# A change to a kernel

A Trainium2 kernel in raw Bass. Each change is traced through the code before it is run; then its result is given, and at the end why.

## The inputs

From the reference program:

~~~python
D_MODEL = 1024
BATCH = 1
SEQ = 1024
DEPTH = 1
N_MEM = 256
MLSTM_HEADS = 4
MLSTM_HEAD_DIM = D_MODEL // 8
SB_HEADS = 4
SB_HEAD_DIM = D_MODEL // 16
MEM_HEADS = 4
MEM_HEAD_DIM = D_MODEL // 16
D_MLSTM = MLSTM_HEADS * MLSTM_HEAD_DIM
D_SB = SB_HEADS * SB_HEAD_DIM
D_MEMX = MEM_HEADS * MEM_HEAD_DIM
D_MIX = D_MLSTM + D_SB + D_MEMX
CONV_WIDTH = 4
CHUNK = 128
Q_BLOCK = 128
EPS = 1e-6
SPLIT_SIZES = (D_MLSTM,) * 5 + (MLSTM_HEADS, MLSTM_HEADS) + (D_SB,) * 4 + (D_MEMX,) * 2
D_IN = sum(SPLIT_SIZES)
kernel_name = "hybrid_mlstm_stickbreak_memxattn_layer"
_drawn_inputs = setup_inputs
def setup_inputs(seed: int = 0) -> dict:
    key = jax.random.key(seed)
    ks = jax.random.split(key, 16)
    f32 = jnp.float32
    nrm = lambda k, s: jax.random.normal(k, s, f32)
    return {
        "x": nrm(ks[0], (BATCH, SEQ, D_MODEL)),
        "mem": nrm(ks[1], (BATCH, N_MEM, D_MODEL)),
        "g_pre": 1.0 + 0.05 * nrm(ks[2], (D_MODEL,)),
        "w_in": nrm(ks[3], (D_MODEL, D_IN)) * D_MODEL ** -0.5,
        "conv_w": nrm(ks[4], (CONV_WIDTH, 2 * D_MLSTM)) * CONV_WIDTH ** -0.5,
        "conv_b": 0.01 * nrm(ks[5], (2 * D_MLSTM,)),
        "i_bias": 0.1 * nrm(ks[6], (MLSTM_HEADS,)),
        "f_bias": jnp.linspace(3.0, 6.0, MLSTM_HEADS, dtype=f32) + 0.1 * nrm(ks[7], (MLSTM_HEADS,)),
        "g_mlstm_head": 1.0 + 0.05 * nrm(ks[8], (D_MLSTM,)),
        "g_sb_head": 1.0 + 0.05 * nrm(ks[9], (D_SB,)),
        "g_mem_head": 1.0 + 0.05 * nrm(ks[10], (D_MEMX,)),
        "g_mem": 1.0 + 0.05 * nrm(ks[11], (D_MODEL,)),
        "w_mem_kv": nrm(ks[12], (D_MODEL, 2 * D_MEMX)) * D_MODEL ** -0.5,
        "w_out": nrm(ks[13], (D_MIX, D_MODEL)) * D_MIX ** -0.5,
        "g_post": 1.0 + 0.05 * nrm(ks[14], (D_MODEL,)),
    }
def setup_inputs(seed=0):
    import zlib
    import numpy as np
    out = dict(_drawn_inputs(seed))
    spreads = {}
    factors = {'conv_b': 21.575,
     'i_bias': 200.0,
     'g_mlstm_head': 15.199,
     'g_sb_head': 4.649,
     'g_mem_head': 4.639,
     'g_mem': 3.259}
    for name, (base, spread) in spreads.items():
        noise = np.random.default_rng([zlib.crc32(name.encode()), seed]).standard_normal(out[name].shape)
        drawn = base * np.exp(spread * noise) if base else spread * noise
        out[name] = __import__('jax').numpy.asarray(drawn.astype(out[name].dtype))
    for name, factor in factors.items():
        out[name] = (out[name] * factor).astype(out[name].dtype)
    return out
~~~

## The kernel

This version passes the check below. Parts that the changes do not touch are left out, as marked.

~~~python
from contextlib import ExitStack
import concourse.bass as bass
from concourse import mybir
ALU = mybir.AluOpType
ACT = mybir.ActivationFunctionType
AX_X = mybir.AxisListType.X
F32 = mybir.dt.float32
F32R = mybir.dt.float32r
BF16 = mybir.dt.bfloat16
P = 128
S = 1024
D = 1024
KT = D // P
NT = S // P
HALF = 512
NM = 256
H = 4
DH = 128
DA = 64
# ... lines 20 to 25 left out
PT_CW, PT_CB, PT_GPRE, PT_GMEM, PT_GM, PT_GS, PT_GC, N_PT = 0, 32, 40, 48, 56, 60, 62, 64
T_KS, T_VS, T_ZS, T_SB, T_CONV, T_VM, T_OUT, T_END = 4, 8, 10, 12, 24, 32, 36, 44
G_KS, G_VS, G_ZS, G_SB, G_CONV, G_VM, G_END = 4, 12, 20, 24, 48, 64, 80
CR = 4
PARTS = 4
ROUNDS = NT // 2
def after(reg, k):
    return reg + (k + 1 + CR)
# ... lines 34 to 51 left out
def hybrid_layer(nc, x, mem, g_pre, w_in, conv_w, conv_b, i_bias, f_bias, g_mlstm_head, g_sb_head,
# ... lines 53 to 60 left out
    with ExitStack() as ctx:
        def sem(name):
            return ctx.enter_context(nc.semaphore(name))
# ... lines 64 to 70 left out
        def place(reg, name, shape, dt=F32):
            n = size[dt]
            for d in shape[1:]:
                n *= d
            t = nc.alloc_sbuf_tensor_at(name, shape, dt, offset=reg["at"])
            reg["at"] += -(-n // 64) * 64
            assert reg["at"] <= reg["end"], name
            return t
# ... lines 79 to 88 left out
        r_c = {"at": at["next"], "end": nc.sbuf_top}
# ... lines 90 to 92 left out
        yg = place(r_yg, "yg", [P, KT, S])
        xr = place(again(r_yg, b_yg), "xr", [P, NT, D])
        qkm = place(r_qk, "qkm", [P, KT, S])
        q = again(r_qk, b_qk)
        mt_hi = place(q, "mt_hi", [P, KT, NM], F32R)
        mt_lo = place(q, "mt_lo", [P, KT, NM], F32R)
        q = again(r_qk, b_qk)
# ... lines 100 to 105 stand in the diff
        gpost = place(q, "gpost", [P, D])
        sq_out = place(q, "sq_out", [P, D])
# ... lines 108 to 110 left out
        mraw = place(q, "mraw", [P, 2, D])
        q = again(r_vm, b_vm)
        row_a = place(q, "row_a", [H, NT, P])
        row_m = place(q, "row_m", [H, NT, P])
        row_b = place(q, "row_b", [H, NT, P])
        row_d = place(q, "row_d", [H, NT, P])
# ... lines 117 to 120 left out
        cb = place(q, "cb", [P, 2, S + 3])
        sg = place(q, "sg", [P, 2, S])
        wraw = place(r_w, "wraw", [P, KT, 264])
        whi = place(r_w, "whi", [P, KT, 264], F32R)
        wlo = place(r_w, "wlo", [P, KT, 264], F32R)
# ... lines 126 to 131 left out
        ts = place(q, "ts", [P, 2, HALF])
# ... lines 133 to 138 left out
        hnc = place(q, "hnc", [P, 2 * H, DA])
        qcz = place(q, "qcz", [P, H, P])
# ... lines 141 to 153 stand in the diff
        cst = place(q, "cst", [P, H, VW])
        hnm = place(q, "hnm", [P, 2, H, P])
        ident = place(r_c, "ident", [P, P])
# ... lines 157 to 160 left out
        pt = place(r_c, "pt", [P, N_PT])
        ifb = place(r_c, "ifb", [H, 2])
        gt = place(r_c, "gt", [P, NT, 2 * H])
        ks = place(r_c, "ks", [P, 2 * H])
        ones = place(r_c, "ones", [P, 1, 1])
        own = place(r_c, "own", [P, 2])
        epsc = place(r_c, "epsc", [P, 1])
# ... lines 168 to 170 left out
        bl_ = place(r_c, "bl", [H, NT])
# ... lines 172 to 174 left out
        cols = place(r_c, "cols", [P, 3, NT * H])
# ... lines 176 to 178 left out
        r8 = place(r_c, "r8", [P, 2 * H])
# ... lines 180 to 184 left out
        r4 = place(r_c, "r4", [P, H])
        ss4 = place(r_c, "ss4", [P, H])
        u4 = place(r_c, "u4", [P, H])
# ... lines 188 to 199 stand in the diff
        w_hi, w_lo = sem("w_hi"), sem("w_lo")
# ... lines 201 to 208 left out
        pj_free = [sem("pj_free0"), sem("pj_free1")]
# ... lines 210 to 212 left out
        ct_done, ct_free = sem("ct_done"), sem("ct_free")
        s_rows = sem("s_rows")
        s_dec = sem("s_dec")
        zs_sig, zs_gate = sem("zs_sig"), sem("zs_gate")
# ... lines 217 to 220 left out
        gs_ready, ts_free = sem("gs_ready"), sem("ts_free")
        cv_first, cv_sum, cv_sig, cv_out = sem("cv_first"), sem("cv_sum"), sem("cv_sig"), sem("cv_out")
# ... lines 223 to 225 left out
        yt_done, y_done = sem("yt_done"), sem("y_done")
# ... lines 227 to 230 left out
        sd_ready, kw_ready, n_done, kv_done = sem("sd_ready"), sem("kw_ready"), sem("n_done"), sem("kv_done")
# ... lines 232 to 242 stand in the diff
            "pe": (z_ready, t_ready, av_done, sc_done, pt2_done, oc_done, yt_done, st_done, kt_done, n_done,
                   kv_done, ym_done, yo_done),
# ... lines 245 to 253 left out
        class Chain:
# ... lines 255 to 260 left out
            def loop(self, it, per, first=0):
                self.n -= first * per
                self.it, self.per, self.base = it, per, self.n
            def end(self, end):
                assert self.n - self.base == self.per
                self.n, self.it = self.base + self.per * end, None
        block = ctx.enter_context(nc.Block())
        @block.sync
        def _(sp):
# ... lines 270 to 273 left out
            def raw(n, slot, src):
# ... lines 275 to 281 stand in the diff
                if n != CW * KT:
                    src = src.rearrange("(c p) -> c p", p=P)
                sp.dma_start(prow[row:row + n, :], src).then_inc(s_par, 16)
                row += n
            for i, src in enumerate((i_bias, f_bias)):
                sp.dma_start(ifb[:, i:i + 1], src.rearrange("(h o) -> h o", o=1)).then_inc(s_par, 16)
            for n in range(2):
                sp.dma_start(wraw[:, :, P * n:P * n + P], w_mem3[:, :, P * n:P * n + P]).then_inc(s_raw[n], 16)
# ... lines 290 to 330 left out
            sp.wait_ge(st_done, after(0, NT - 1))
            sp.wait_ge(k_staged, after(0, NT - 1))
            sp.wait_ge(q_scaled, after(0, NT - 1))
# ... lines 334 to 348 stand in the diff
            chain = Chain(pool, self_pool)
# ... lines 350 to 368 left out
            def low(n, slot, dst=None, col=None):
                pool.wait_ge(w_hi, n + 1)
                raw = wraw[:, :, P * slot:P * slot + P]
                if dst is None:
                    hi, lo = whi[:, :, P * slot:P * slot + P], wlo[:, :, P * slot:P * slot + P]
# ... lines 374 to 385 stand in the diff
                pool.wait_ge(pj_free[half], G_VS // 2)
            with pool.Fori(0, 2) as hp:
                for what, j, part in order:
                    if what == "scores" and j % 2 == 0:
                        i = j // 2
                        pool.wait_ge(z_ready, after(hp * 16, 2 * i - 3))
                        pool.tensor_tensor(qz[:, i % 2, :, :],
                                           qk_s[:, bass.ds(hp * S + i * P, P)].unsqueeze(1).broadcast_to([P, 2, P]),
                                           own[:, :].unsqueeze(2).broadcast_to([P, 2, P]), ALU.mult).then_inc(q_staged, 1)
                    if what == "proj" and j % 2 == 1 and part == PARTS - 1:
                        low(T_SB + hp * 6 + j // 2, (j // 2) % 2)
            with pool.Fori(0, 4) as it:
                for a in range(2):
                    low(T_CONV + it * 2 + a, a)
# ... lines 400 to 408 stand in the diff
                    c = pool.tensor_tensor(qcz[:, 2 * m:2 * m + 2, :],
                                           q_c[:, m, P * b:P * b + P].unsqueeze(1).broadcast_to([P, 2, P]),
# ... lines 411 to 421 stand in the diff
                pool.wait_ge(kt_done, after(c0, a - 2))
                pool.tensor_tensor(kst[:, b, :, :], qkm[:, H:2 * H, tok],
                                   ones[:, :, :].broadcast_to([P, H, P]), ALU.mult).then_inc(k_staged, 1)
                pool.wait_ge(s_nm[b], c0 * 8 + 16 * (a // 2 + 1))
                pool.tensor_tensor(dm[:, b, :, :], dm[:, b, :, :],
                                   maskd[:, :].unsqueeze(1).broadcast_to([P, H, P]), ALU.add).then_inc(nm_masked, 1)
# ... lines 428 to 434 left out
            with pool.Fori(0, ROUNDS - 1) as it:
                for a in range(2):
                    stage(it * 2, a + 2)
# ... lines 438 to 448 stand in the diff
            WEIGHTS_STAY = [(0, i, k) for k in range(KT) for i in range(2)] + [(1, 0, k) for k in range(KT)]
            WEIGHTS_MOVE = [(i, 0, k) for k in range(KT) for i in range(2)] + [(0, 1, k) for k in range(KT)]
            def product(dst, stat, move, passes, lo, first=0, end=3 * KT, before=None):
                for n in range(first, end):
                    i, j, k = passes[n]
                    if n == LOW and lo is not None:
                        pe.wait_ge(w_lo, lo)
# ... lines 456 to 461 left out
            def feature_group(slot, half, lo, part=None, b=None, before=None):
                size = 3 * KT // PARTS
                first, end = (0, 3 * KT) if part is None else (size * part, size * (part + 1))
# ... lines 465 to 582 left out
            def v_group(n):
                if n % NT == 0:
                    pe.wait_ge(w_hi, T_VM + 2 * (n // NT) + 2)
                pe.wait_ge(pj_free[n % 2], G_VM // 2 + n // 2)
                token_group(n % NT, n % 2, 256, T_VM + 2 * (n // NT) + 2).then_inc(pj_done, 1)
            def turn_out(b):
                pe.wait_ge(hn_ready, after(0, b))
                pe.wait_ge(y_done, after(0, b - 1))
                for m in range(4):
                    last = pe.transpose(bank(7, P, P * m), hnc[:, 2 * m:2 * m + 2, :].rearrange("p a b -> p (a b)"),
                                        ident[:, :])
                last.then_inc(yt_done, 1)
# ... lines 595 to 600 left out
                last.then_inc(sc_done, 1)
# ... lines 602 to 609 stand in the diff
                for m in range(2 * H):
                    last = pe.transpose(bank(4 + m // 4, P, P * (m % 4)), pc[:, m // 2, P * (m % 2):P * (m % 2) + P],
                                        ident[:, :])
# ... lines 613 to 619 stand in the diff
                for h in range(H):
# ... lines 621 to 624 left out
            for half in range(2):
                pe.wait_ge(pj_free[half], G_END // 2)
# ... lines 627 to 678 left out
            def output(reg, a, half):
                y = (y_first[0][:, :, :], y_first[1][:, :, :]) if a == 0 else (whi[:, :, P:2 * P], wlo[:, :, P:2 * P])
                return product(bank(2 * a + half), lambda i, k: y[i][:, k, :],
                               lambda j, k: htp[j][:, k, HALF * half:HALF * half + HALF], WEIGHTS_MOVE,
                               T_OUT + 4 * half + 4 if isinstance(reg, int) and reg == 0 else None)
# ... lines 684 to 687 left out
            pe.wait_ge(w_hi, T_END)
            output(0, 0, 1).then_inc(yo_done, 1)
            pe.wait_ge(y_lo, after(0, 1))
            pe.wait_ge(ygm_done, after(0, NT - 1))
            output(0, 1, 0)
            output(0, 1, 1).then_inc(yo_done, 1)
            with pe.Fori(1, ROUNDS) as it:
# ... lines 695 to 701 stand in the diff
            start(act, "act")
            chain = Chain(act, self_act)
            def func(dst, src, f, **kw):
                return act.activation(dst, src, f, **kw)
            act.preload_act_table_set("natural_log_exp_and_others")
            act.wait_ge(c_ready, 1)
            def high(n, slot, half_n, freed, col=None):
                act.wait_ge(s_raw[slot], half_n * 16 + 16)
# ... lines 710 to 722 stand in the diff
            act.wait_ge(pt_done, 1)
            func(pt[:, :], bank(7, N_PT), ACT.Copy).then_inc(pt_ready, 1)
            def split_high(n, dst, width, g):
                act.wait_ge(tr_done, n + 1)
                func(dst, bank(2 + n % 6, width), ACT.Copy, scale=g).then_inc(hi_done, 1)
            act.wait_ge(pt_ready, 1)
            for k in range(KT):
                split_high(k, mt_hi[:, k, :], NM, pt[:, PT_GMEM + k:PT_GMEM + k + 1])
# ... lines 731 to 751 stand in the diff
                     ).then_inc(pj_free[b], 1)
            sb_copy(G_KS, 0, 0, 0)
            x_high(1)
# ... lines 755 to 766 stand in the diff
            flat = lambda r: r[:, :, :].rearrange("h c t -> h (c t)")
            func(flat(row_a), ps[0:H, 2 * HALF:4 * HALF], ACT.Identity, bias=ifb[:, 0:1]).then_inc(row_act, 1)
            func(flat(row_m), ps[0:H, 4 * HALF:6 * HALF], ACT.Identity, bias=ifb[:, 1:2]).then_inc(row_act, 1)
            act.wait_ge(row_dve, 1)
            func(flat(row_b), flat(row_b), ACT.Exp, scale=-1.0).then_inc(row_act, 1)
# ... lines 772 to 794 stand in the diff
                          allow_slow_non_contiguous=True).then_inc(s_dec, 16)
            with act.Fori(0, 2) as hp:
                for what, j, part in order:
# ... lines 798 to 807 left out
                    if what == "proj" and part == PARTS - 1:
# ... lines 809 to 812 left out
                        if tile < 2:
                            func(ygf[:, bass.ds(hp * (2 * S) + (tile * S + half * HALF), HALF)], bank(half), ACT.Sigmoid
                                 ).then_inc(pj_free[half], 1)
                        elif tile < 4:
                            act.wait_ge(ts_free, after(hp * 4, j - 4 - 2))
                            func(ts[:, half, :], bank(half), ACT.Sigmoid).then_inc(gs_ready, 1)
                        elif tile == 4:
                            func(ygf[:, bass.ds(hp * S + (6 * S + half * HALF), HALF)], bank(half), ACT.Sigmoid
# ... lines 821 to 826 stand in the diff
                    m = it * 2 + a
                    for half in range(2):
                        act.wait_ge(pj_done, it * 4 + (G_CONV + 2 * a + half + 1))
# ... lines 830 to 841 stand in the diff
                    func(sg[:, a, :], qk, ACT.Sigmoid).then_inc(cv_sig, 1)
            act.preload_act_table_set("natural_log_exp_and_others")
            def probabilities(b):
                act.wait_ge(mx_ready, after(0, b))
                act.wait_ge(pt2_done, after(0, b - 1))
                for h in range(H):
                    c = func(pc[:, h, :], bank(2 + h // 2, NM, NM * (h % 2)), ACT.Exp, bias=nmx[:, h:h + 1],
                             scale=DA ** -0.5, accum_out=sums[:, h:h + 1])
# ... lines 850 to 857 left out
            for b in range(NT):
# ... lines 859 to 872 left out
                func(sqc[:, H:2 * H, :].rearrange("p h e -> p (h e)"), bank(6, H * DA), ACT.Square
                     ).then_inc(sqc_ready, 1)
# ... lines 875 to 881 stand in the diff
                for h in range(H):
                    c = func(dm[:, b, h, :], dm[:, b, h, :], ACT.Exp, bias=col(c0, 0, a, h))
# ... lines 884 to 930 left out
            def out_rms(it, a):
                act.wait_ge(yo_done, after(it * 2, a))
                chain(func(sq_out[:, :], ps[:, 2 * a * HALF:(2 * a + 2) * HALF], ACT.Square, accum_out=sso[:, a:a + 1]))
                chain(func(sso[:, a:a + 1], sso[:, a:a + 1], ACT.Ln, bias=epsc[:, :], scale=1.0 / D))
                act.wait_ge(on_ready, after(it * 2, a - 2))
                func(rso[:, a:a + 1], sso[:, a:a + 1], ACT.Exp, scale=-0.5).then_inc(rso_ready, 1)
            y_high(0, 1)
            act.wait_ge(s_gp, 16)
            with act.Fori(0, ROUNDS - 1) as it:
                chain.loop(it, 4)
                for a in range(2):
# ... lines 942 to 949 stand in the diff
            chain = Chain(dve, self_dve)
            def scale(i, src, t, at0):
                dve.wait_ge(rs_ready, i + 1)
                for k in range(2):
                    dve.tensor_scalar(src[:, t + k, :], src[:, t + k, :], rsx[:, at0 + k:at0 + k + 1], None,
                                      ALU.mult).then_inc(xn_ready, 1)
# ... lines 956 to 974 left out
            for n in range(2):
                dve.wait_ge(pj_done, n + 1)
                dve.tensor_copy(k_c[:, n, :], bank(n, NM)).then_inc(pj_free[n], 1)
            x_low(0)
            scale(3, xr, 4, 4)
            for n in range(2):
                dve.wait_ge(pj_done, n + 3)
# ... lines 982 to 987 stand in the diff
                dve.tensor_copy(v_s[:, tt, :], bank(tt % 2, 256)).then_inc(pj_free[tt % 2], 1)
            def raw_gate(n):
                a, half = n // 2, n % 2
                dve.wait_ge(pj_done, G_ZS + n + 1)
                dve.tensor_copy(yg[:, 4 + a, HALF * half:HALF * half + HALF], bank(half)).then_inc(pj_free[half], 1)
            raw_gate(0)
            step = Chain(dve, row_dve)
            flat = lambda r: r[:, :, :].rearrange("h c t -> h (c t)")
            dve.wait_ge(row_act, 2)
            step(dve.scalar_tensor_tensor(out=flat(row_b), in0=flat(row_m), scalar=-1.0, in1=flat(row_m),
# ... lines 998 to 1003 stand in the diff
                                          op0=ALU.min, op1=ALU.subtract))
# ... lines 1005 to 1014 stand in the diff
            step(dve.tensor_tensor(row_d[:, :, :], row_a[:, :, :], ml[:, :].unsqueeze(2).broadcast_to([H, NT, P]),
                                   ALU.subtract))
            step(dve.scalar_tensor_tensor(out=flat(row_b), in0=flat(row_b), scalar=-1.0, in1=flat(row_m),
                                          op0=ALU.mult, op1=ALU.subtract))
            step(dve.tensor_tensor(row_iw[:, :, :], mp[:, :].unsqueeze(2).broadcast_to([H, NT, P]), row_m[:, :, :],
# ... lines 1020 to 1031 stand in the diff
                def shares(j):
                    hh, n = j % 2, P * (j // 2 + 1)
# ... lines 1034 to 1060 left out
                for what, j, part in order:
# ... lines 1062 to 1073 left out
                    if what == "values" and (i < 4 or part == 1):
# ... lines 1075 to 1078 left out
                        dve.tensor_copy(os_[:, :, :, :].rearrange("p i h e -> p (i h e)")[
                            :, bass.ds(hp * (2 * DA) + (i * H * DA + hh * DA), DA)], bank(7, DA)).then_inc(o_ev, 1)
                    if what == "proj" and part == PARTS - 1:
                        if late is not None:
                            gates(late)
                        late = j
# ... lines 1085 to 1122 stand in the diff
                dve.wait_ge(oc_done, after(0, b - 1))
# ... lines 1124 to 1129 stand in the diff
                dve.tensor_tensor(u8[:, :], ss8[:, :], r8[:, :], ALU.mult).then_inc(ssc_ready, 1)
                dve.wait_ge(rsc_ready, after(0, b))
                chain(dve.tensor_tensor(cf8[:, :], l8[:, :], r8[:, :], ALU.mult))
                dve.wait_ge(yt_done, after(0, b - 1))
                dve.tensor_tensor(hnc[:, 0:H, :], os_[:, :, :, :].rearrange("p i h e -> p (i h) e")[
# ... lines 1135 to 1141 stand in the diff
            dve.wait_ge(s_dec, 16)
            def decayed_scores(c0, a):
# ... lines 1144 to 1179 left out
            def chunk_round(c0, first=False, final=False):
                for a in range(2):
# ... lines 1182 to 1185 left out
                    mean_squares(c0, a)
                    if not (first and a == 0):
# ... lines 1188 to 1193 stand in the diff
                chunk_round(it * 2)
            chain.end(ROUNDS - 1)
# ... lines 1196 to 1203 left out
            def out_norm(it, a):
                dve.wait_ge(rso_ready, after(it * 2, a))
                dve.wait_ge(s_out[a], it * 16 + 16)
                dve.scalar_tensor_tensor(out=ot[:, a, :], in0=ps[:, 2 * a * HALF:(2 * a + 2) * HALF],
                                         scalar=rso[:, a:a + 1], in1=gpost[:, :], op0=ALU.mult, op1=ALU.mult
                                         ).then_inc(on_ready, 1)
            y_low(0, 1)
            dve.wait_ge(s_gp, 16)
            with dve.Fori(0, ROUNDS - 1) as it:
# ... lines 1213 to 1220 stand in the diff
    import numpy as _np
# ... lines 1222 to 1235 left out
~~~

## The check

Each version is built for the chip and then run in the instruction-level simulator with its race detector on. The run must end, and the outputs must be finite and agree with the reference within bounds. A version can fail by a data race, a semaphore race, a deadlock, NaN or inf, wrong values, a read of memory that it has not written, or a refusal by the build. The simulator fills memory that was never written with NaN and refuses most reads of bytes that still belong to an earlier tile.

## Change 1, to the kernel above

~~~diff
--- before.py
+++ after.py
@@ -100,6 +100,7 @@
         qk_s = place(q, "qk_s", [P, 4 * S])
         v_s = place(q, "v_s", [P, NT, H * DA])
         row_iw = place(q, "row_iw", [H, NT, P])
+        row_e = place(q, "row_e", [H, NT, P])
         q = again(r_qk, b_qk)
         xt = place(q, "xt", [P, 2, D])
         ot = place(q, "ot", [P, 2, D])
@@ -141,13 +142,13 @@
         q = again(r_wk, b_wk)
         dm = place(q, "dm", [P, 2, H, P])
         iwb = place(q, "iwb", [P, 2, H, P])
-        sd = place(q, "sd", [P, 2, H, P])
         sqm = place(q, "sqm", [P, H, P])
         q = again(r_os, b_os)
         y_first = [place(q, name, [P, KT, P], F32R) for name in ("y_first_hi", "y_first_lo")]
         q = again(r_qc, b_qc)
         kst = place(q, "kst", [P, 2, H, P])
         qs2 = place(q, "qs2", [P, 2, H, P])
+        sd = place(q, "sd", [P, 2, H, P])
         q = {"at": b_w + KT * 264 * 4, "end": r_w["end"]}
         kw = place(q, "kw", [P, 2, H, P])
         ns = place(q, "ns", [P, 2, H, VW])
@@ -188,12 +189,13 @@
         l4 = place(r_c, "l4", [P, H])
         cf4 = place(r_c, "cf4", [P, H])
         sso = place(r_c, "sso", [P, 2])
+        sso_half = place(r_c, "sso_half", [P, 1])
         rso = place(r_c, "rso", [P, 2])
         ps = ctx.enter_context(nc.psum_tensor("ps", [P, 8 * HALF], F32))
         def bank(b, n=HALF, off=0, parts=P):
             return ps[0:parts, b * HALF + off:b * HALF + off + n]
         s_par = sem("s_par")
-        s_mem = sem("s_mem")
+        s_mem = [sem("s_mem0"), sem("s_mem1")]
         s_x = [sem(f"s_x{i}") for i in range(4)]
         s_raw = [sem("s_raw0"), sem("s_raw1")]
         s_gw = sem("s_gw")
@@ -232,11 +234,13 @@
         c_upd, ns_ready, sqm_ready, ssm_ready = sem("c_upd"), sem("ns_ready"), sem("sqm_ready"), sem("ssm_ready")
         rsm_ready, hnm_ready, ym_done, ygm_done = sem("rsm_ready"), sem("hnm_ready"), sem("ym_done"), sem("ygm_done")
         y_hi, y_lo, yo_done = sem("y_hi"), sem("y_lo"), sem("yo_done")
+        yo_half, ot_last = sem("yo_half"), sem("ot_last")
         s_xt = [sem("s_xt0"), sem("s_xt1")]
         s_gp = sem("s_gp")
         rso_ready, on_ready, ot_ready = sem("rso_ready"), sem("on_ready"), sem("ot_ready")
         s_out = [sem("s_out0"), sem("s_out1")]
         self_act, self_dve, self_pool = sem("self_act"), sem("self_dve"), sem("self_pool")
+        dve_low = sem("dve_low")
         vm_ones = sem("vm_ones")
         cb_zero, cst_zero, waited = sem("cb_zero"), sem("cst_zero"), sem("waited")
         starts_at_cr = {
@@ -275,7 +279,8 @@
                 sp.wait_ge(w_hi, n - 1)
                 sp.wait_ge(w_lo, n - 1)
                 sp.dma_start(wraw[:, :, P * slot:P * slot + P], src).then_inc(s_raw[slot], 16)
-            sp.dma_start(mraw[:, :, :], mem[0].rearrange("(t p) d -> p t d", p=P)).then_inc(s_mem, 16)
+            for t in range(2):
+                sp.dma_start(mraw[:, t, :], mem[0][P * t:P * t + P, :]).then_inc(s_mem[t], 16)
             row = 0
             for src, n in ((conv_w.rearrange("j (c p) -> (j c) p", p=P), CW * KT), (conv_b, KT), (g_pre, KT),
                            (g_mem, KT), (g_mlstm_head, 4), (g_sb_head, 2), (g_mem_head, 2)):
@@ -334,15 +339,26 @@
             for a in range(2):
                 sp.sem_inc(s_out[a], 16)
             sp.dma_start(gpost[:, :], bass.AP(g_post.tensor, 0, [[0, P], [1, D]])).then_inc(s_gp, 16)
-            with sp.Fori(0, ROUNDS) as it:
-                for a in range(2):
-                    sp.wait_ge(ot_ready, after(it * 2, a - 2))
-                    sp.dma_start(xt[:, a, :], x[0][bass.ds(it * 256 + a * P, P), :]).then_inc(s_xt[a], 16)
-                for a in range(2):
-                    sp.wait_ge(ot_ready, after(it * 2, a))
-                    sp.dma_start(out[0][bass.ds(it * 256 + a * P, P), :], ot[:, a, :]).then_inc(s_out[a], 16)
+            def residual_in(it, a):
+                sp.wait_ge(ot_ready, after(it * 2, a - 2))
+                sp.dma_start(xt[:, a, :], x[0][bass.ds(it * 256 + a * P, P), :]).then_inc(s_xt[a], 16)
+            def result_out(it, a):
+                sp.wait_ge(ot_ready, after(it * 2, a))
+                sp.dma_start(out[0][bass.ds(it * 256 + a * P, P), :], ot[:, a, :]).then_inc(s_out[a], 16)
+            with sp.Fori(0, ROUNDS - 1) as it:
+                for a in range(2):
+                    residual_in(it, a)
+                for a in range(2):
+                    result_out(it, a)
             for a in range(2):
-                sp.wait_ge(s_out[a], 16 * (ROUNDS + 1))
+                residual_in(ROUNDS - 1, a)
+            result_out(ROUNDS - 1, 0)
+            for half, added, count in ((1, ot_ready, after(0, NT - 1)), (0, ot_last, 1)):
+                sp.wait_ge(added, count)
+                cols_ = slice(HALF * half, HALF * half + HALF)
+                sp.dma_start(out[0][S - P:S, cols_], ot[:, 1, cols_]).then_inc(s_out[1], 16)
+            for a in range(2):
+                sp.wait_ge(s_out[a], 16 * (ROUNDS + 1 + a))
         @block.gpsimd
         def _(pool):
             start(pool, "pool")
@@ -374,12 +390,18 @@
                 else:
                     hi, lo = ht_hi[:, :, col], ht_lo[:, :, col]
                 pool.tensor_tensor(lo, raw, hi.bitcast(F32), ALU.subtract).then_inc(w_lo, 1)
+            def low_by_dve(n, count):
+                pool.wait_ge(w_lo, n)
+                pool.wait_ge(dve_low, count)
+                pool.sem_inc(w_lo, 1)
             for n in range(T_VS):
                 low(n, n % 2)
             pool.wait_ge(gw_hi, 1)
             pool.tensor_tensor(wlo[:, :, 256:264], wraw[:, :, 256:264], whi[:, :, 256:264].bitcast(F32),
                                ALU.subtract).then_inc(gw_lo, 1)
-            for n in range(T_VS, T_SB):
+            low(T_VS, 0)
+            low_by_dve(T_VS + 1, 1)
+            for n in range(T_ZS, T_SB):
                 low(n, n % 2)
             pool.wait_ge(lo_done, 24)
             for half in range(2):
@@ -400,9 +422,7 @@
             pool.wait_ge(pj_free[0], G_CONV // 2)
             pool.wait_ge(pj_free[1], G_CONV // 2)
             pool.wait_ge(av_done, after(0, 2 * NSEG - 1))
-            chain(pool.memset(r8[:, :], 1.0))
-            for a in range(2):
-                low(T_VM + a, a)
+            pool.memset(r8[:, :], 1.0)
             for b in range(NT):
                 pool.wait_ge(sc_done, after(0, b - 1))
                 for m in range(2):
@@ -411,11 +431,13 @@
                                            own[:, :].unsqueeze(2).broadcast_to([P, 2, P]), ALU.mult)
                 c.then_inc(qc_staged, 1)
                 if b == 0:
+                    for a in range(2):
+                        low(T_VM + a, a)
                     pool.wait_ge(cv_out, after(0, 7))
                     pool.memset(vm4[:, :, :, DH:VW], 1.0).then_inc(vm_ones, 1)
                 if b == NT // 2:
-                    for a in range(2):
-                        low(T_VM + 2 + a, a)
+                    low(T_VM + 2, 0)
+                    low_by_dve(T_VM + 3, 2)
             def stage(c0, a):
                 b = a % 2
                 tok = bass.ds(c0 * P + a * P, P)
@@ -438,11 +460,15 @@
                     low_out(it * 2, a)
             low_out(NT - 2, 0)
             low_out(NT - 2, 1)
-            with pool.Fori(0, ROUNDS) as it:
-                for a in range(2):
-                    pool.wait_ge(on_ready, after(it * 2, a))
-                    pool.wait_ge(s_xt[a], it * 16 + 16)
-                    pool.tensor_tensor(ot[:, a, :], ot[:, a, :], xt[:, a, :], ALU.add).then_inc(ot_ready, 1)
+            def residual(it, a, first=0):
+                pool.wait_ge(on_ready, after(it * 2, a))
+                pool.wait_ge(s_xt[a], it * 16 + 16)
+                pool.tensor_tensor(ot[:, a, first:D], ot[:, a, first:D], xt[:, a, first:D], ALU.add).then_inc(ot_ready, 1)
+            with pool.Fori(0, ROUNDS - 1) as it:
+                for a in range(2):
+                    residual(it, a)
+            residual(ROUNDS - 1, 0)
+            residual(ROUNDS - 1, 1, HALF)
         @block.tensor
         def _(pe):
             LOW = 2 * KT
@@ -602,8 +628,8 @@
             scores(0)
             for b in range(NT):
                 v_group(2 * b)
-                if b:
-                    turn_out(b - 1)
+                if b == 0:
+                    v_group(1)
                 pe.wait_ge(p_ready, after(0, b))
                 pe.wait_ge(pa_ev, after(0, b - 1))
                 pe.wait_ge(pd_ev, after(0, b - 1))
@@ -613,7 +639,9 @@
                 last.then_inc(pt2_done, 1)
                 if b < NT - 1:
                     scores(b + 1)
-                v_group(2 * b + 1)
+                if b:
+                    v_group(2 * b + 1)
+                    turn_out(b - 1)
                 pe.wait_ge(pa_ev, after(0, b))
                 pe.wait_ge(pd_ev, after(0, b))
                 pe.wait_ge(hn_ready, after(0, b - 1))
@@ -695,7 +723,7 @@
                 for a in range(2):
                     pe.wait_ge(y_lo, after(it * 2, a))
                     pe.wait_ge(on_ready, after(it * 2, a - 2))
-                    output(it, a, 0)
+                    output(it, a, 0).then_inc(yo_half, 1)
                     output(it, a, 1).then_inc(yo_done, 1)
         @block.scalar
         def _(act):
@@ -710,13 +738,14 @@
                 act.wait_ge(pj_done, freed)
                 dst = whi[:, :, P * slot:P * slot + P] if col is None else ht_hi[:, :, col]
                 func(dst, wraw[:, :, P * slot:P * slot + P], ACT.Copy).then_inc(w_hi, 1)
-            def rms(tiles, src, at0):
+            def rms(tiles, src, at0, landed=None):
                 for i, t in enumerate(tiles):
+                    if landed is not None:
+                        act.wait_ge(landed[i], 16)
                     chain(func(sq_in[:, :], src[:, t, :], ACT.Square, accum_out=ssx[:, at0 + i:at0 + i + 1]))
                 chain(func(ssx[:, at0:at0 + 2], ssx[:, at0:at0 + 2], ACT.Ln, bias=epsc[:, :], scale=1.0 / D))
                 func(rsx[:, at0:at0 + 2], ssx[:, at0:at0 + 2], ACT.Exp, scale=-0.5).then_inc(rs_ready, 1)
-            act.wait_ge(s_mem, 16)
-            rms((0, 1), mraw, 8)
+            rms((0, 1), mraw, 8, s_mem)
             for n in range(2):
                 act.wait_ge(s_raw[n], 16)
                 func(whi[:, :, P * n:P * n + P], wraw[:, :, P * n:P * n + P], ACT.Copy).then_inc(w_hi, 1)
@@ -731,21 +760,22 @@
             def x_rms(i):
                 act.wait_ge(s_x[i], 16)
                 rms((2 * i, 2 * i + 1), xr, 2 * i)
-            def x_high(h2):
-                for k in range(KT):
+            def x_high(h2, ks_=range(KT)):
+                for k in ks_:
                     split_high(8 + 8 * h2 + k, ht_hi[:, k, HALF * h2:HALF * h2 + HALF], HALF,
                                pt[:, PT_GPRE + k:PT_GPRE + k + 1])
             x_rms(0)
             x_rms(1)
             high(2, 0, 1, 1)
+            x_high(0, range(0, 4))
             high(3, 1, 1, 2)
-            x_high(0)
+            x_high(0, range(4, KT))
             x_rms(2)
+            high(4, 0, 2, 4)
+            high(5, 1, 2, 4)
             x_rms(3)
             act.wait_ge(s_gw, 16)
             func(whi[:, :, 256:264], wraw[:, :, 256:264], ACT.Copy).then_inc(gw_hi, 1)
-            high(4, 0, 2, 4)
-            high(5, 1, 2, 4)
             def sb_copy(g, tile, half, b):
                 act.wait_ge(pj_done, g + 1)
                 func(qk_s[:, tile * S + half * HALF:tile * S + half * HALF + HALF], bank(b), ACT.Copy
@@ -755,12 +785,12 @@
             sb_copy(G_KS + 1, 1, 0, 1)
             sb_copy(G_KS + 2, 0, 1, 0)
             high(T_KS + 2, 0, T_KS // 2 + 1, G_KS + 3)
+            high(T_KS + 3, 1, T_KS // 2 + 1, G_KS + 4)
             sb_copy(G_KS + 3, 1, 1, 1)
-            high(T_KS + 3, 1, T_KS // 2 + 1, G_KS + 4)
             for a in range(2):
-                for half in range(2):
-                    sb_copy(G_KS + 4 + 2 * a + half, 2 + a, half, half)
+                sb_copy(G_KS + 4 + 2 * a, 2 + a, 0, 0)
                 high(T_VS + a, a, T_VS // 2, G_KS + 4 + 2 * a + 2)
+                sb_copy(G_KS + 5 + 2 * a, 2 + a, 1, 1)
             for a in range(2):
                 high(T_ZS + a, a, T_ZS // 2, G_ZS)
             act.wait_ge(rt_done, 1)
@@ -772,23 +802,17 @@
             act.wait_ge(row_act, 3)
             func(flat(row_b), flat(row_b), ACT.Ln, bias=onec[0:H, :]).then_inc(row_act, 1)
             high(T_SB, 0, T_SB // 2, G_ZS + 2)
+            high(T_SB + 1, 1, T_SB // 2, G_SB)
             act.wait_ge(row_dve, 16)
             func(flat(row_iw), flat(row_iw), ACT.Exp).then_inc(row_act, 1)
+            act.wait_ge(ct_done, 1)
+            func(cols[:, 0, :], bank(6, NT * H), ACT.Copy)
+            func(cols[:, 1:3, :].rearrange("p r n -> p (r n)"), bank(6, 2 * NT * H, NT * H), ACT.Exp).then_inc(ct_free, 1)
+            act.preload_act_table_set("sigmoid_and_others")
             act.wait_ge(row_dve, 17)
             act.dma_start(rows_dram[0].rearrange("h (c t) -> h c t", c=NT), row_m[:, :, :]).then_inc(s_rows, 16)
             act.wait_ge(row_act, 5)
             act.dma_start(rows_dram[1].rearrange("h (c t) -> h c t", c=NT), row_iw[:, :, :]).then_inc(s_rows, 16)
-            high(T_SB + 1, 1, T_SB // 2, G_SB)
-            act.wait_ge(ct_done, 1)
-            func(cols[:, 0, :], bank(6, NT * H), ACT.Copy)
-            func(cols[:, 1:3, :].rearrange("p r n -> p (r n)"), bank(6, 2 * NT * H, NT * H), ACT.Exp).then_inc(ct_free, 1)
-            for n in range(4):
-                a, half = n // 2, n % 2
-                act.wait_ge(pj_free[half], G_ZS // 2 + a + 1)
-                if n >= 2:
-                    act.wait_ge(zs_gate, n - 1)
-                func(ts[:, n % 2, :], yg[:, 4 + a, HALF * half:HALF * half + HALF], ACT.Sigmoid).then_inc(zs_sig, 1)
-            act.wait_ge(zs_gate, 4)
             act.wait_ge(s_rows, 32)
             act.dma_start(dec[:, :, :].rearrange("p h (c o) -> p (h c) o", o=1),
                           bass.AP(rows_dram.tensor, H * S + P - 1, [[0, P], [P, H * NT], [1, 1]]),
@@ -821,6 +845,14 @@
                                  ).then_inc(gs_ready, 1)
                         if half == 1:
                             high(None, tile % 2, hp * 3 + (T_SB + tile + 2) // 2, hp * 12 + (G_SB + j + 1))
+            for n in range(4):
+                a, half = n // 2, n % 2
+                act.wait_ge(pj_free[half], G_ZS // 2 + a + 1)
+                if n < 2:
+                    act.wait_ge(ts_free, after(0, 2 * 4 - 1))
+                else:
+                    act.wait_ge(zs_gate, n - 1)
+                func(ts[:, n % 2, :], yg[:, 4 + a, HALF * half:HALF * half + HALF], ACT.Sigmoid).then_inc(zs_sig, 1)
             act.wait_ge(cb_zero, 1)
             with act.Fori(0, 4) as it:
                 for a in range(2):
@@ -830,12 +862,12 @@
                         act.wait_ge(cv_sum, after(it * 2, a - 2))
                         func(cb[:, a, 3 + HALF * half:3 + HALF * half + HALF], bank(half), ACT.Copy
                              ).then_inc(pj_free[half], 1)
+                    high(None, a, it + (T_CONV // 2 + 1), it * 4 + (G_CONV + 2 * a + 2))
                     for half in range(2):
                         act.wait_ge(pj_free[half], it * 2 + (G_CONV // 2 + a + 1))
                     qk = qkm[:, :, :].rearrange("p m t -> p (m t)")[:, bass.ds(m * S, S)]
                     func(qk, cb[:, a, 3:3 + S], ACT.Identity, bias=pt[:, bass.ds(m + PT_CB, 1)],
                          scale=pt[:, bass.ds(m + (PT_CW + 3 * KT), 1)]).then_inc(cv_first, 1)
-                    high(None, a, it + (T_CONV // 2 + 1), it * 4 + (G_CONV + 2 * a + 2))
                     act.wait_ge(cv_sum, after(it * 2, a))
                     act.wait_ge(cv_out, after(it * 2, a - 2))
                     act.sem_inc(waited, 1)
@@ -875,7 +907,6 @@
                 act.wait_ge(ssc_ready, after(0, b))
                 chain(func(l8[:, :], u8[:, :], ACT.Ln, bias=epsc[:, :], scale=1.0 / DA))
                 func(l8[:, :], l8[:, :], ACT.Exp, scale=-0.5).then_inc(rsc_ready, 1)
-            act.wait_ge(y_done, after(0, NT - 1))
             def decays(c0, a):
                 b = a % 2
                 act.wait_ge(nm_masked, after(c0, a))
@@ -942,8 +973,15 @@
                     out_rms(it, a)
                     y_high(it + 1, a)
             chain.end(ROUNDS - 1)
-            for a in range(2):
-                out_rms(ROUNDS - 1, a)
+            out_rms(ROUNDS - 1, 0)
+            act.wait_ge(yo_half, 2 * (ROUNDS - 1))
+            chain(func(sq_out[:, 0:HALF], bank(2), ACT.Square, accum_out=sso[:, 1:2]))
+            act.wait_ge(yo_done, after(0, NT - 1))
+            chain(func(sq_out[:, HALF:D], bank(3), ACT.Square, accum_out=sso_half[:, :]))
+            chain(func(sso[:, 1:2], sso_half[:, :], ACT.Identity, bias=sso[:, 1:2]))
+            chain(func(sso[:, 1:2], sso[:, 1:2], ACT.Ln, bias=epsc[:, :], scale=1.0 / D))
+            act.wait_ge(on_ready, after(0, NT - 3))
+            func(rso[:, 1:2], sso[:, 1:2], ACT.Exp, scale=-0.5).then_inc(rso_ready, 1)
         @block.vector
         def _(dve):
             start(dve, "dve")
@@ -982,6 +1020,11 @@
                 dve.tensor_copy(v_c[:, n, :], bank(n, NM)).then_inc(pj_free[n], 1)
             scale(4, xr, 6, 6)
             x_low(1)
+            def low(n):
+                dve.wait_ge(w_hi, n + 1)
+                dve.tensor_tensor(wlo[:, :, P:2 * P], wraw[:, :, P:2 * P], whi[:, :, P:2 * P].bitcast(F32),
+                                  ALU.subtract).then_inc(dve_low, 1)
+            low(T_VS + 1)
             for tt in range(NT):
                 dve.wait_ge(pj_done, G_VS + tt + 1)
                 dve.tensor_copy(gt[:, tt, :], bank(tt % 2, 8, 256)).then_inc(gt_ready, 1)
@@ -998,6 +1041,7 @@
                                           op0=ALU.mult, op1=ALU.max))
             step(dve.memset(flat(row_d), 1.0))
             step(dve.memset(row_d[:, :, 0:1], 0.0))
+            step(dve.memset(flat(row_e), 0.0))
             raw_gate(1)
             dve.wait_ge(row_act, 4)
             step(dve.scalar_tensor_tensor(out=flat(row_m), in0=flat(row_m), scalar=0.0, in1=flat(row_b),
@@ -1005,10 +1049,9 @@
             step(dve.tensor_tensor_scan(flat(row_b), flat(row_d), flat(row_m), 0.0, ALU.mult, ALU.add))
             step(dve.tensor_tensor(flat(row_a), flat(row_a), flat(row_b), ALU.subtract))
             step(dve.tensor_copy(bl_[:, :], row_b[:, :, P - 1]))
-            step(dve.memset(flat(row_d), 0.0))
-            step(dve.tensor_copy(row_d[:, 1:NT, 0], bl_[:, 0:NT - 1]))
+            step(dve.tensor_copy(row_e[:, 1:NT, 0], bl_[:, 0:NT - 1]))
             raw_gate(2)
-            step(dve.tensor_tensor_scan(flat(row_m), flat(row_d), flat(row_a), 0.0, ALU.add, ALU.max))
+            step(dve.tensor_tensor_scan(flat(row_m), flat(row_e), flat(row_a), 0.0, ALU.add, ALU.max))
             step(dve.tensor_copy(ml[:, :], row_m[:, :, P - 1]))
             step(dve.memset(mp[:, 0:1], 0.0))
             step(dve.tensor_tensor(mp[:, 1:NT], bl_[:, 0:NT - 1], ml[:, 0:NT - 1], ALU.add))
@@ -1020,12 +1063,6 @@
                                    ALU.subtract))
             step(dve.tensor_scalar(flat(row_m), flat(row_m), -1.0, None, ALU.mult))
             raw_gate(3)
-            for n in range(4):
-                a, half = n // 2, n % 2
-                y = yg[:, 4 + a, HALF * half:HALF * half + HALF]
-                dve.wait_ge(zs_sig, n + 1)
-                dve.scalar_tensor_tensor(out=y, in0=y, scalar=pt[:, PT_GS + a:PT_GS + a + 1], in1=ts[:, n % 2, :],
-                                         op0=ALU.mult, op1=ALU.mult).then_inc(zs_gate, 1)
             with dve.Fori(0, 2) as hp:
                 chain.loop(hp, 16 + 4)
                 ygf = yg[:, :, :].rearrange("p m t -> p (m t)")
@@ -1085,38 +1122,47 @@
                 if late is not None:
                     gates(late)
             chain.end(2)
+            for n in range(4):
+                a, half = n // 2, n % 2
+                y = yg[:, 4 + a, HALF * half:HALF * half + HALF]
+                dve.wait_ge(zs_sig, n + 1)
+                dve.scalar_tensor_tensor(out=y, in0=y, scalar=pt[:, PT_GS + a:PT_GS + a + 1], in1=ts[:, n % 2, :],
+                                         op0=ALU.mult, op1=ALU.mult).then_inc(zs_gate, 1)
             dve.wait_ge(av_done, after(0, 2 * NSEG - 1))
             dve.memset(cb[:, :, 0:3], 0.0).then_inc(cb_zero, 1)
-            with dve.Fori(0, 4) as it:
-                chain.loop(it, 4)
-                for a in range(2):
-                    m = it * 2 + a
-                    qk = qkm[:, :, :].rearrange("p m t -> p (m t)")[:, bass.ds(m * S, S)]
-                    dve.wait_ge(cv_first, after(it * 2, a))
-                    for j in (2, 1, 0):
-                        c = dve.scalar_tensor_tensor(out=qk, in0=cb[:, a, j:j + S],
-                                                     scalar=pt[:, bass.ds(m + (PT_CW + j * KT), 1)], in1=qk,
-                                                     op0=ALU.mult, op1=ALU.add)
-                        if j:
-                            chain(c)
-                    c.then_inc(cv_sum, 1)
-                    dve.wait_ge(cv_sig, after(it * 2, a))
-                    dve.scalar_tensor_tensor(out=qk, in0=qk, scalar=ks[:, bass.ds(m, 1)], in1=sg[:, a, :],
-                                             op0=ALU.mult, op1=ALU.mult).then_inc(cv_out, 1)
-            chain.end(4)
-            def gate(b):
-                dve.wait_ge(yt_done, after(0, b))
-                y = yg[:, 4:8, P * b:P * b + P]
-                dve.tensor_tensor(y, y, bank(7).rearrange("p (m t) -> p m t", m=4), ALU.mult).then_inc(y_done, 1)
             def maximum(b):
                 dve.wait_ge(sc_done, after(0, b))
                 chain(dve.tensor_reduce(mx[:, :], ps[:, 2 * HALF:4 * HALF].rearrange("p (h m) -> p h m", h=H),
                                         AX_X, ALU.max))
                 dve.tensor_scalar(nmx[:, :], mx[:, :], -(DA ** -0.5), None, ALU.mult).then_inc(mx_ready, 1)
-            maximum(0)
+            def conv_tile(it, a):
+                m = it * 2 + a
+                qk = qkm[:, :, :].rearrange("p m t -> p (m t)")[:, bass.ds(m * S, S)]
+                dve.wait_ge(cv_first, after(it * 2, a))
+                for j in (2, 1, 0):
+                    c = dve.scalar_tensor_tensor(out=qk, in0=cb[:, a, j:j + S],
+                                                 scalar=pt[:, bass.ds(m + (PT_CW + j * KT), 1)], in1=qk,
+                                                 op0=ALU.mult, op1=ALU.add)
+                    if j:
+                        chain(c)
+                c.then_inc(cv_sum, 1)
+                if isinstance(m, int) and m == 7:
+                    maximum(0)
+                dve.wait_ge(cv_sig, after(it * 2, a))
+                dve.scalar_tensor_tensor(out=qk, in0=qk, scalar=ks[:, bass.ds(m, 1)], in1=sg[:, a, :],
+                                         op0=ALU.mult, op1=ALU.mult).then_inc(cv_out, 1)
+            with dve.Fori(0, 3) as it:
+                chain.loop(it, 4)
+                for a in range(2):
+                    conv_tile(it, a)
+            chain.end(3)
+            for a in range(2):
+                conv_tile(3, a)
+            def gate(b):
+                dve.wait_ge(yt_done, after(0, b))
+                y = yg[:, 4:8, P * b:P * b + P]
+                dve.tensor_tensor(y, y, bank(7).rearrange("p (m t) -> p m t", m=4), ALU.mult).then_inc(y_done, 1)
             for b in range(NT):
-                if b:
-                    gate(b - 1)
                 dve.wait_ge(p_ready, after(0, b))
                 chain(dve.reciprocal(r8[:, H:2 * H], sums[:, :]))
                 dve.wait_ge(pt2_done, after(0, b))
@@ -1124,6 +1170,10 @@
                 dve.tensor_copy(pct[:, 0:HALF], bank(4)).then_inc(pd_ev, 1)
                 if b < NT - 1:
                     maximum(b + 1)
+                if b == NT // 2 - 1:
+                    low(T_VM + 3)
+                if b:
+                    gate(b - 1)
                 dve.wait_ge(sqc_ready, after(0, b))
                 chain(dve.tensor_reduce(ss8[:, :], sqc[:, :, :], AX_X, ALU.add))
                 chain(dve.tensor_tensor(ss8[:, :], ss8[:, :], r8[:, :], ALU.mult))
@@ -1135,7 +1185,6 @@
                     :, H * b:H * b + H, :], cf8[:, 0:H].unsqueeze(2).broadcast_to([P, H, DA]), ALU.mult)
                 dve.tensor_tensor(hnc[:, H:2 * H, :], bank(6, H * DA).rearrange("p (h e) -> p h e", h=H),
                                   cf8[:, H:2 * H].unsqueeze(2).broadcast_to([P, H, DA]), ALU.mult).then_inc(hn_ready, 1)
-            gate(NT - 1)
             dve.wait_ge(pj_done, G_END)
             chain(dve.memset(cst[:, :, :], 0.0))
             dve.sem_inc(cst_zero, 1)
@@ -1188,6 +1237,7 @@
                         gated(c0, a - 1)
                     normed(c0, a)
             decayed_scores(0, 0)
+            gate(NT - 1)
             chunk_round(0, first=True)
             with dve.Fori(1, ROUNDS - 1) as it:
                 chain.loop(it, 2 * 6, 1)
@@ -1213,8 +1263,19 @@
                 for a in range(2):
                     out_norm(it, a)
                     y_low(it + 1, a)
-            for a in range(2):
-                out_norm(ROUNDS - 1, a)
+            out_norm(ROUNDS - 1, 0)
+            dve.wait_ge(rso_ready, after(0, NT - 1))
+            dve.wait_ge(s_out[1], 16 * ROUNDS)
+            for half in (1, 0):
+                cols_ = slice(HALF * half, HALF * half + HALF)
+                c = dve.scalar_tensor_tensor(out=ot[:, 1, cols_], in0=bank(2 + half), scalar=rso[:, 1:2],
+                                             in1=gpost[:, cols_], op0=ALU.mult, op1=ALU.mult)
+                if half:
+                    c.then_inc(on_ready, 1)
+                else:
+                    chain(c)
+            dve.wait_ge(s_xt[1], 16 * ROUNDS)
+            dve.tensor_tensor(ot[:, 1, 0:HALF], ot[:, 1, 0:HALF], xt[:, 1, 0:HALF], ALU.add).then_inc(ot_last, 1)
 _INS = ["x", "mem", "g_pre", "w_in", "conv_w", "conv_b", "i_bias", "f_bias", "g_mlstm_head", "g_sb_head",
         "g_mem_head", "g_mem", "w_mem_kv", "w_out", "g_post"]
 def kernel(**inputs):
~~~

### Trace

1. The hunks, in order.
 - `row_e` is added in the qk region. `sd` moves from the wk region to the qc region, so `sqm` drops 4096 bytes.
 - `sso_half`, `yo_half`, `ot_last` and `dve_low` are new. `s_mem` becomes a pair.
 - Sync: `mem` load split in two; last output round peeled; tile 7 stored in halves.
 - Pool: `low_by_dve` for T_VS+1 and T_VM+3; `r8` memset unchained; `low(T_VM+a)` after the first `qcz`; last residual is a half.
 - PE: `v_group(1)` early, `turn_out(b-1)` late, `yo_half` increment.
 - Act: `high` calls moved, zs sigmoids after the hp loop, `y_done` wait gone, last rms in halves.
 - Vector: `low`, `row_e`, zs gates moved, conv peeled with `maximum(0)` inside, `gate` later, last norm in halves.

2. Does `row_e` fit? qk_s takes 4*1024*4 = 16384 bytes, v_s 8*256*4 = 8192, row_iw 4096, row_e 4096: 32768. `qkm` in the same region is 8*1024*4 = 32768, so it ends exactly where qkm ends. Bytes 28672 to 32767 lie beyond mt_hi and mt_lo (16384 together). Their next writer is conv tile 7, by Act. Act has waited `row_dve, 16`, and the scan reading row_e is step 10, so that reuse is ordered.

3. Do the row_dve counts shift? Old: row_b 1, memsets 2 and 3, min 4, scan 5, row_a 6, bl 7, memset 8, copy 9, scan 10. New: memset row_e is 4, min 5, scan 6, row_a 7, bl 8, copy 9, scan 10. From 9 on they agree; `row_dve, 1` still means row_b. row_e is zeroed before the copy and both are chained before the scan, and the scan sees the same numbers as the old row_d.

4. `sd` at qc+8192 needs 4096 bytes, 12288 in all. The region's declarations are left out, so its size and old tenants are not shown. Its first write is in `decayed_scores(0, 0)`, whose lines are also left out.

5. Early `high` moves. `high(T_KS+3)` waits pj_done 8, group 7 done. Group 7 uses bank 1, freed by sb_copy(G_KS+1), which precedes. `high(T_VS)` waits 10: group 9 needs bank 1, freed by sb_copy(7), already issued. `high(T_VS+1)` waits 12: group 11 needs the copy of group 9, issued at the end of trip a=0. No cycle. `high(4)` and `high(5)` wait pj_done 4 before `x_rms(3)`. Vector itself waits pj_done 4 for v_c before `scale(4, ...)`, so groups 2 and 3 never depended on x_rms(3). `high(3)` now follows four `x_high` steps; whether PE transposes x before group 3 is in lines left out, an open place.

6. `high(T_SB+1)` now precedes `row_dve, 16`. It waits pj_done 24; group 23 needs raw_gate(1), which stands before Vector's `row_act, 4` wait, and Act has already given 4. PE's placing of the ct transposes is left out.

7. `low_by_dve(9, 1)`: Pool waits w_lo 9, its own last count, then dve_low 1, then increments to 10. Vector's `low(9)` waits w_hi 10, which needs Act and group 11, copied by Act. For T_VM+3: w_lo 35, dve_low 2, then 36. Increment order on w_lo is fixed by the waits. Vector's low(35) at b=3 comes after maximum(4) and waits w_hi 36. PE at b=3 gives scores(4), then v_group(7), waiting pj_free[1] 35 from the copy of group 5. The Act `high(T_VM+3)` position is left out: before Act's ssc_ready(3) it works, after it there would be a cycle. PE needs those weights at the top of b=4, which suits a place in trip 3, but the line is not printed.

8. `r8` memset unchained. Its reader is Vector, after p_ready(0), mx_ready, sc_done and qc_staged. qc_staged rides on a later Pool instruction. The Trainium skill's GPSIMD reference says each core starts instruction N+1 only after its share of N, and completion joins all eight, so completion of `c` covers the memset.

9. zs move. Act waits `ts_free, after(0, 7)`: two trips of four gates, all eight. Slots 0 and 1 are then free; n=2 waits zs_gate 1, n=3 waits 2. Vector's zs gates follow `chain.end(2)`, so no cross wait. yg tiles 4 and 5 are kept: the hp loop writes tiles 0 to 3 and 6, 7. The sigmoid table is preloaded after the Exp on cols. Whether a later DMA into the bytes of `ts` waited only for ts_free is in left-out Sync lines.

10. Conv peel. The loop gives 3 trips of 4 chained steps, `end(3)`, then static tiles m=6,7. cv_first waits are after(6, a), the same values. `maximum(0)` sits after cv_sum of m=7. It needs sc_done(0): PE has finished all conv groups, whose last copies precede cv_first(7); Pool's qcz(0) now precedes `low(T_VM)`. Act's high(T_VM+1) waits pj_done 64, group 63 done, and precedes cv_first(7). No one waits for cv_out(7) before scores(0) in printed lines; `vm_ones` comes after qc_staged.

11. PE attention loop. b=0: v 0, v 1, transposes, scores(1). v_group(1) needs pj_free[1] 32, met by the conv copies. b=1: v 2, transposes, scores(2), v 3, turn_out(0), waiting hn_ready(0). Vector at b=1: pct copy, maximum(2), gate(0) waiting yt_done(0); PE reaches it without anything later from Vector. hnc is rewritten only after yt_done(b-1). b=7: gate(6), and gate(7) after decayed_scores(0,0). A hidden PE wait of y_done(7) before the first st product would close a cycle; lines 627 to 678 do not show one either way. The removed Act wait stood before the decays; Act's decays change `dm` only after nm_masked.

12. The tail. yo_half: three trips of two give 6, and Act waits 2*3 = 6, tile 7 half 0, bank 2, while PE writes bank 3: different banks. Squares, Identity sum, Ln are chained. rso[:,1] waits on_ready after(0,5), tile 5's norm. Vector waits s_out[1] 64 = 16+48. Half 1 goes first with on_ready 12; Pool adds columns 512 to 1023 only. Half 0 is chained, then s_xt[1] 64, then the add and ot_last 1. s_out[1] ends at 16+48+32 = 96 = 16*(4+1+1), s_out[0] at 80. Both halves are disjoint bytes.

13. `s_mem`: each tile's Square waits its own 16, and the Vector reads follow rs_ready.

14. Weighing. No printed line gives a fault. The riskiest new access is Vector's write of wlo slot 1 for T_VM+3, closed for PE by `pool.wait_ge(dve_low, count)`. The remaining danger is a cycle through hidden order: w_hi 36 in trip 3, group 3 against the x transposes, or y_done(7). The forecast is a pass, with deadlock as the main alternative and a race on reused `ts` or `sd` bytes next.

Verdict before the run: it passes the check (chance of passing: 72 in 100).

### Result

The version passed the check.

## Why change 1 passed

A near version failed with a semaphore race:

~~~text
SemaphoreRace: Pool (I-502) increments semaphore 111:w_lo from 9 to 10 and is not ordered after SP (I-185)'s wait for it >= 9, which can be met by Pool (I-500) (incremented it to 9) and also by this update: on hardware the wait may pass after either.
~~~

From that version to this one (the hunks that bear on the fault; 9 others are left out):

~~~diff
--- before.py
+++ after.py
@@ -378,5 +391,6 @@
                     hi, lo = ht_hi[:, :, col], ht_lo[:, :, col]
                 pool.tensor_tensor(lo, raw, hi.bitcast(F32), ALU.subtract).then_inc(w_lo, 1)
-            def low_by_dve(count):
+            def low_by_dve(n, count):
+                pool.wait_ge(w_lo, n)
                 pool.wait_ge(dve_low, count)
                 pool.sem_inc(w_lo, 1)
@@ -387,5 +401,5 @@
                                ALU.subtract).then_inc(gw_lo, 1)
             low(T_VS, 0)
-            low_by_dve(1)
+            low_by_dve(T_VS + 1, 1)
             for n in range(T_ZS, T_SB):
                 low(n, n % 2)
@@ -424,5 +438,5 @@
                 if b == NT // 2:
                     low(T_VM + 2, 0)
-                    low_by_dve(2)
+                    low_by_dve(T_VM + 3, 2)
             def stage(c0, a):
                 b = a % 2
~~~

The fragile place is the handover of one weight tile from Pool to Vector. `low(T_VS, 0)` raises `w_lo` from 8 to 9 when its subtraction ends. `low_by_dve` then raises it to 10 with a bare `pool.sem_inc(w_lo, 1)`. `pool.wait_ge(dve_low, count)` shows only that Vector's half is done.

The near version lacked `pool.wait_ge(w_lo, n)`. Its message names I-500, which takes `w_lo` to 9, and I-502, which takes it from 9 to 10. SP's wait for at least 9 could be met by either. That wait is likely the `sp.wait_ge(w_lo, n - 1)` for tile 10, which reloads `wraw` slot 0, the bytes the subtraction of tile 8 reads. An early increment could let the reload start too soon (not run).

The rule that an increment which a wait did not count must be ordered after that wait, or after the increments that the wait counted, fits the message. The Trainium skill's PSUM page says why the hazard is real: a sequencer instruction waits only for earlier instructions to be dispatched, not completed.

Here Pool first waits for `w_lo` 9, so the count reaches 9 only through the subtraction. `low_by_dve(T_VM + 3, 2)` waits for 35 likewise.

On a chip. No chip run of this version is shown, and a pass in the simulator leaves that open.

The trace in hindsight. The forecast was right. Step 7 decided it: Pool waits for `w_lo` 9 and then `dve_low` 1, so the increments stand in one order. It did not follow this to SP's wait or to the reload of `wraw` slot 0, and step 14 credited only `pool.wait_ge(dve_low, count)`, a line that the failing near version also had.



Steps 4, 5, 6, 7, 9 and 11 left doubts on unprinted lines. The pass settles, for the checker, the cycles feared around group 3, `w_hi` 36 and `y_done`, and races on the bytes of `ts` and `sd`. What the removed Act wait guarded is still unproved.

To carry over. When one engine increments a semaphore on behalf of another and also increments it by its own compute instructions, check that a wait or an explicit drain orders the bare increment after its own earlier count, or that the bare increment is ordered after the wait which that count meets, and find which reload waits on that count.
